# A change to a kernel

A Trainium2 kernel in raw Bass. Each change is traced through the code before it is run; then its result is given, and at the end why.

## The inputs

From the reference program:

~~~python
D_MODEL = 1024
BATCH = 1
SEQ = 128
DEPTH = 2
DEC_BATCH = 1
DEC_SEQ = 128
PAST_LEN = 128
GRID_W = 64
HEAD_DIM = 64
A_HEADS = 6
A_KV_HEADS = 2
A_GROUP = A_HEADS // A_KV_HEADS
WINDOW = 128
B_HEADS = 4
B_DK = 64
B_DV = 64
CHUNK = 64
F_BIAS = 3.0
C_HEADS = 6
C_Q_RANK = 256
C_KV_RANK = 128
C_NOPE = 64
C_ROPE = 32
C_QK = C_NOPE + C_ROPE
C_V = 64
A_Q = A_HEADS * HEAD_DIM
A_KV = A_KV_HEADS * HEAD_DIM
B_QK = B_HEADS * B_DK
B_V = B_HEADS * B_DV
C_OUT = C_HEADS * C_V
D_MIX = A_Q + B_V + C_OUT
IN_SIZES = (A_Q, A_KV, A_KV, B_QK, B_QK, B_V, B_V, 4 * B_HEADS, C_Q_RANK, C_KV_RANK, C_ROPE)
IN_SPLITS = tuple(sum(IN_SIZES[:i + 1]) for i in range(len(IN_SIZES) - 1))
D_IN = sum(IN_SIZES)
D_FF = 2816
N_EXPERTS = 8
TOP_K = 2
D_FF_EXPERT = 3584
N_DENSE = (DEPTH + 1) // 2
N_MOE = DEPTH // 2
Q_BLOCK = 128
ROPE_THETA = 10000.0
EPS = 1e-6
NEG_INF = -1e30
kernel_name = 'hybrid_diffusion_swa_mlstm_mla_step'
~~~

The reference program's inputs, by name, type and shape:

~~~text
x_prompt: float32 [1, 128, 1024]
x_sample: float32 [1, 128, 1024]
c: float32 [1, 1024]
cache_swa_k: float32 [1, 2, 128, 2, 64]
cache_swa_v: float32 [1, 2, 128, 2, 64]
cache_mla_ckv: float32 [1, 2, 128, 128]
cache_mla_krope: float32 [1, 2, 128, 32]
state_mlstm_C: float32 [1, 2, 2, 4, 64, 64]
state_mlstm_n: float32 [1, 2, 2, 4, 64]
state_mlstm_m: float32 [1, 2, 2, 4]
c_ctx: float32 [1024]
ada_w: float32 [2, 1024, 6144]
ada_b: float32 [2, 6144]
norm1_g: float32 [2, 1024]
norm2_g: float32 [2, 1024]
w_in: float32 [2, 1024, 2096]
a_qn_g: float32 [2, 64]
a_kn_g: float32 [2, 64]
a_sink: float32 [2, 6]
b_gate_b: float32 [2, 16]
b_hn_g: float32 [2, 64]
c_qa_g: float32 [2, 256]
c_kva_g: float32 [2, 128]
c_wuq: float32 [2, 256, 576]
c_wukv: float32 [2, 128, 768]
c_qn_g: float32 [2, 96]
c_kn_g: float32 [2, 96]
w_out: float32 [2, 1024, 1024]
ffn_w1: float32 [1, 1024, 2816]
ffn_w3: float32 [1, 1024, 2816]
ffn_w2: float32 [1, 2816, 1024]
moe_router: float32 [1, 1024, 8]
moe_w1: float32 [1, 8, 1024, 3584]
moe_w3: float32 [1, 8, 1024, 3584]
moe_w2: float32 [1, 8, 3584, 1024]
~~~

## The kernel

This version passes the check below. Parts that the changes do not touch are left out, as marked.

~~~python
import concourse.bass as bass
from concourse import mybir
from contextlib import ExitStack
import numpy as np
D = 1024
TOK = 128
DEPTH = 2
KD = D // 128
HD = 64
A_H, A_KV, A_G = 6, 2, 3
B_H = 4
C_H, C_NOPE, C_ROPE, C_V = 6, 64, 32, 64
# ... lines 13 to 16 left out
D_FF, N_EXP, D_FFE = 2816, 8, 3584
# ... lines 18 to 83 left out
def build_program(nc, I, O):
    f32, i32, u32, f32r = mybir.dt.float32, mybir.dt.int32, mybir.dt.uint32, mybir.dt.float32r
    ALU, ACT, AX = mybir.AluOpType, mybir.ActivationFunctionType, mybir.AxisListType
    ctx = ExitStack()
    with ctx:
        def sb(name, shape, dt=f32):
            return ctx.enter_context(nc.sbuf_tensor(name, shape, dt))
        def sem(name):
            return ctx.enter_context(nc.semaphore(name))
        ring = sb("ring", [128, N_SLOT, SLOT])
        x = sb("x", [128, 2, D])
        xr = sb("xr", [128, 2, D])
        xnT = sb("xnT", [128, 2, KD, TOK])
# ... lines 97 to 108 left out
        modT = sb("modT", [128, 4, KD, 2])
        modS = sb("modS", [128, 2, KD, 2])
        cT32 = sb("cT32", [128, KD, 32])
        ngT = sb("ngT", [128, 4 * KD])
        router = sb("router", [128, KD, N_EXP])
# ... lines 114 to 120 left out
        bias = sb("bias", [128, 2, 512])
# ... lines 122 to 127 left out
        MOD = nc.dram_tensor("gate_rows", (DEPTH, 2, 2, 2 * D), f32).ap()
        PS = ctx.enter_context(nc.psum_tensor("PS", [128, 8, 512], f32))
# ... lines 130 to 137 left out
        def bank(b, n=512, parts=128, a=0):
            return PS[0:parts, b, a:a + n]
        def banks(b, n, parts=128):
            return PS[0:parts, :, :].rearrange("p b n -> p (b n)")[:, b * 512:b * 512 + n]
        ident = K("ident")
        def to_all(column):
            return column.broadcast_to([column.shape[0], 128])
        ones = to_all(K("s_le_t")[:, 127:128])
# ... lines 146 to 148 left out
        xn_flat = xnT[:, :, :, :].rearrange("p s k t -> p (s k t)")
        hid_e = xn_flat[:, 0:FE]
        hid = [xn_flat[:, 0:512], xn_flat[:, 512:1024]]
        y_e = xn_flat[:, 1024:2048]
# ... lines 153 to 158 stand in the diff
        n_done = zeros[:, 0:1]
        row_x = sb("row_x", [128, 2, 2], i32)
        row_y = sb("row_y", [128, 2, 2], i32)
        XY = nc.dram_tensor("expert_rows", (2 * N_EXP + 1, 128, D), f32).ap()
        def num_(s):
            return xr[:, s, 0:520]
        def sig_(s):
            return xr[:, s, 520:776]
# ... lines 167 to 188 left out
        xe_hi = parts[:, 6 * SLOT:6 * SLOT + 1024].rearrange("p (k t) -> p k t", k=KD)
        xe_lo = parts[:, 6 * SLOT + 1024:7 * SLOT].rearrange("p (k t) -> p k t", k=KD)
        t_hi = parts[:, 7 * SLOT:7 * SLOT + FE]
        t_lo = parts[:, 7 * SLOT + FE:8 * SLOT]
        cols = {}
        at = 0
        for name, w in (("var", 18), ("rs", 18), ("tmp", 18), ("bits", 18), ("mx", 6), ("nm", 6), ("ls", 6), ("es", 6), ("sq", 6),
# ... lines 196 to 202 stand in the diff
        MFB = sb("MFB", [8, 3, 128])
        def c_(s, name, n=None):
            a, w = cols[name]
            return SM(s, a, n or w)
# ... lines 207 to 326 left out
        for f in range(N_FE):
            expert_order += [(kind, f, i) for kind in ("w1", "w3") for i in range(PIECES[f])]
            if f:
                expert_order += [("w2", f - 1, i) for i in range(PIECES[f - 1])]
        expert_order += [("w2", N_FE - 1, i) for i in range(PIECES[N_FE - 1])]
# ... lines 332 to 335 left out
        slot_full = [sem(f"slot_full{i}") for i in range(N_SLOT)]
        slot_used = sem("slot_used")
        hi_ready = sem("hi_ready")
        split_done = sem("split_done")
        first_in, x_in = sem("first_in"), sem("x_in")
        small_in = [sem(f"small_in{l}") for l in range(DEPTH)]
# ... lines 342 to 348 stand in the diff
        setup_T, c_ready, ng_ready, zeros_ready = sem("setup_T"), sem("c_ready"), sem("ng_ready"), sem("zeros_ready")
        names = ["modrow_ready", "turned", "mod_ready", "turned_out", "rows_h", "turned_h", "out_h", "mod_h",
                 "ssq_ready", "xr_ready", "xr_T", "xnT_a", "xnT_d", "x_done",
                 "h_ready",
                 "qkA_ready", "TA", "TA_ready", "SA", "nmA", "PA", "PTA", "PTA_a", "PTA_d", "OA", "oA",
                 "cn_ready", "TC", "TC_ready", "C_mm", "C_heads", "C_headsx", "C_sq", "qkC_ready", "TC1", "TC1_a",
                 "TC1_d", "TC2", "TC2_a", "SC", "nmC", "PC", "PTC", "PTC_a", "PTC_d", "OC", "oC",
                 "absf_ready", "log_ready", "lf_ready", "bc_T", "u_ready", "qkB_T", "uT_S", "run_ready", "M_mm",
# ... lines 357 to 363 stand in the diff
        Q = {n: sem(n) for n in names}
        def summed(eng, n, it=None):
# ... lines 366 to 368 left out
        def _(sp):
            for n, (_, pieces) in enumerate(loads):
# ... lines 371 to 373 left out
                elif m >= 0:
# ... lines 375 to 393 left out
            sp.wait_ge(Q["pass_ready"], 1)
# ... lines 395 to 397 left out
            for s, name in ((0, "y_prompt"), (1, "y_sample")):
                sp.wait_ge(Q["x_done"], 7 + s)
                sp.dma_start(O[name][0], x[:, s, :]).then_inc(y_out, 16)
            sp.wait_ge(y_out, 32)
# ... lines 402 to 407 left out
        def _(pool):
# ... lines 409 to 436 left out
            for l in range(DEPTH):
# ... lines 438 to 453 left out
                if l:
                    pool.wait_ge(Q["x_done"], 4)
                for j in range(2):
                    g = 3 * l + 1 + j
                    pool.wait_ge(Q["modrow_ready"], g + 1)
                    for s in range(2):
                        pool.dma_start(MOD[l, j, s, :].rearrange("(j c) -> j c", j=4), modrow[s:128:32, g % 2, :]).then_inc(mod_put, 16)
# ... lines 461 to 471 stand in the diff
                    pool.indirect_dma_start(XY.rearrange("b p c -> (b p) c"),
                                            bass.IndirectOffsetOnAxis(row_x[:, s, j:j + 1].bitcast(u32), 0),
                                            xr[:, s, :], None).then_inc(xe_put, 16)
            pool.wait_ge(xe_put, 16 * 4)
            pool.wait_ge(Q["pass_ready"], 1)
            last = pool.value_load(n_pass[0:1, 1:2], min_val=N_EXP - 1, max_val=2 * N_EXP - 1)
            with pool.Fori(0, last) as it:
                pool.wait_ge(Q["gather_mm"], it * 2 + 2)
                pool.dma_start(xr[:, 0, :], XY[bass.ds(it + 1, 1), :, :].rearrange("b p c -> p (b c)")).then_inc(xe_in, 16)
# ... lines 481 to 493 left out
        def _(pe):
            mm, tr = nc.tensor.matmul, nc.tensor.transpose
            def wait(name, v):
                pe.wait_ge(Q[name], v)
# ... lines 498 to 508 left out
            def T(out, src):
                k = src.shape[0]
                return tr(out, src, ident[0:k, 0:k])
            pe.wait_ge(first_in, 16 * N_FIRST)
            T(bank(0, 2 * KD), crow[:, :])
            T(bank(1, 4 * KD), ngrow[:, :]).then_inc(setup_T, 1)
# ... lines 515 to 582 left out
            def norm_T(l, j, s):
                wait("xr_ready", 4 * l + 2 * j + s + 1)
                for k in range(KD):
                    last = T(bank(4 * s + k // 4, 128, a=128 * (k % 4)), xr[:, s, 128 * k:128 * k + 128])
                last.then_inc(Q["xr_T"], 1)
            def norm_done(l, j, s):
                wait("xnT_a", 4 * l + 2 * j + s + 1)
                wait("xnT_d", 4 * l + 2 * j + s + 1)
# ... lines 591 to 603 left out
            def scores_softmax_out(l, s, X, qT, kT, v, n_kt):
# ... lines 605 to 611 left out
                last.then_inc(Q["S" + X], 1)
                yield
                wait("P" + X, u + 1)
# ... lines 615 to 617 left out
                last.then_inc(Q["PT" + X], 1)
                yield
                wait("PT" + X + "_a", u + 1)
                wait("PT" + X + "_d", u + 1)
# ... lines 622 to 627 left out
                last.then_inc(Q["O" + X], 1)
# ... lines 629 to 659 left out
            def group_B(l, s):
# ... lines 661 to 693 left out
                if s == 0:
# ... lines 695 to 698 left out
                    mm(out[:, :, 4:8], to_all(ident[:, 0:1]), m16[:, :, 4:8], start=True, stop=True).then_inc(Q["last_mm"], 1)
# ... lines 700 to 778 left out
            def out_proj(l, s):
# ... lines 780 to 782 left out
                last.then_inc(Q["o_T"], 1)
# ... lines 784 to 805 left out
            def dense_ffn():
# ... lines 807 to 841 left out
                norm_T(0, 1, 1)
# ... lines 843 to 851 left out
                    if f < N_FF - 1:
                        down(f - 1)
                down(N_FF - 2, (0,))
# ... lines 855 to 880 stand in the diff
                                last = mm(bank(2 + half, 128, a=128 * k), xr[:, s, a:a + 128], P[:, s, :],
                                          start=(s == 0), stop=(s == 1))
                        last.then_inc(Q["gather_mm"], 1)
                def take():
                    for half in range(2):
                        for k in range(4):
# ... lines 887 to 895 stand in the diff
                def expert(it, final):
                    def wait_it(name, per, v):
# ... lines 898 to 902 left out
                    def up(kind, f):
# ... lines 904 to 906 left out
                        per = KD // PIECES[f]
                        for i in range(PIECES[f]):
                            if f == 0 and kind == "w1" and i in (0, PIECES[0] // 2):
# ... lines 910 to 973 left out
            for l in range(DEPTH):
# ... lines 975 to 983 left out
                for i in range(10 if l else 0):
                    next(in0)
                    if i == 3:
                        norm_T(l, 0, 1)
# ... lines 988 to 993 left out
                norm_T(l, 1, 0)
                next(out1)
                next(out1)
# ... lines 997 to 1005 stand in the diff
        def _(act):
            A = nc.scalar.activation
            chain = [0]
            def wait(name, v):
                act.wait_ge(Q[name], v)
            def link(ins):
                chain[0] += 1
                ins.then_inc(act_chain, 1)
                act.wait_ge(act_chain, chain[0])
            for dst, src, s in ((crow[0:KD, :], I["c_ctx"].rearrange("(k p) -> k p", p=128), first_in),
                                (crow[KD:2 * KD, :], I["c"].rearrange("a (k p) -> (a k) p", p=128), first_in),
                                (cst[:, :], I["consts"], first_in),
                                (ngrow[0:2 * KD, :], I["norm1_g"].rearrange("l (k p) -> (l k) p", p=128), first_in),
                                (ngrow[2 * KD:4 * KD, :], I["norm2_g"].rearrange("l (k p) -> (l k) p", p=128), first_in),
                                (x[:, 0, :], I["x_prompt"][0], x_in), (x[:, 1, :], I["x_sample"][0], x_in)):
# ... lines 1021 to 1035 left out
            def c_parts():
                act.wait_ge(setup_T, 1)
                act.wait_ge(zeros_ready, 3)
                A(cT32[:, :, 0:2], bank(0, 2 * KD).rearrange("p (s k) -> p k s", s=2), ACT.Silu).then_inc(c_ready, 1)
            def split_hi(n):
                act.wait_ge(slot_full[n % N_SLOT], full_at[n])
                act.wait_ge(slot_used, hi_after[n] + 1)
                A(hi_part[n], slot(n), ACT.Copy).then_inc(hi_ready, 1)
# ... lines 1044 to 1060 left out
            def norm(l, j, s):
                nu = 4 * l + 2 * j + s
                if nu >= 2:
# ... lines 1064 to 1070 stand in the diff
                if nu < 2:
                    wait("mod_h", 1)
                else:
                    wait("mod_ready", 2 * l + j + 1)
                for k in range(4):
                    last = A(xnT[:, s, k, :], bank(4 * s, 128, a=128 * k), ACT.Identity,
                             scale=modS[:, j, k, s:s + 1], bias=modT[:, 2 * j, k, s:s + 1])
                last.then_inc(Q["xnT_a"], 1)
                if nu in (2, 3):
                    wait("xnT_a", nu + 1)
                    wait("o_T", 2)
                    act.wait_ge(out_sem[0], 16 * 4)
                    act.wait_ge(state_out[0], 16 * 3)
                    A(a_hi[:, 0:4, 128 * s:128 * s + 128], xnT[:, s, 0:4, :], ACT.Copy).then_inc(Q["xs_hi"], 1)
            def in_proj(l, s):
                for n in range(5):
# ... lines 1087 to 1089 left out
                    A(h[:, s, c0:c1], bank(in_bank(l, s, n), c1 - c0), ACT.Copy).then_inc(Q["h_ready"], 1)
                    yield
            def softmax(l, s, X, scale, n_kt):
                u = 2 * l + s
                wait("nm" + X, u + 1)
                p = R(s, SQ, 6 * n_kt * 128)
                w = 128 * n_kt
                for hi in range(6):
                    last = A(p[:, w * hi:w * hi + w], banks(4 * s + hi // 3 * 2, 3 * w)[:, w * (hi % 3):w * (hi % 3) + w], ACT.Exp,
                             bias=c_(s, "nm")[:, hi:hi + 1],
                             scale=scale if X == "A" else c_(s, "sq")[:, hi:hi + 1], accum_out=c_(s, "ls")[:, hi:hi + 1])
                if X == "A":
                    last = A(c_(s, "es"), c_(s, "es"), ACT.Exp)
                last.then_inc(Q["P" + X], 1)
                yield
                wait("PT" + X, u + 1)
                n = 512 * n_kt
                A(R(s, QK, n), banks(4 * s, n), ACT.Copy).then_inc(Q["PT" + X + "_a"], 1)
                yield
                yield
            def group_A(l, s):
# ... lines 1111 to 1113 left out
                A(R(s, QKT, n), banks(4 * s, n), ACT.Copy).then_inc(Q["TA_ready"], 1)
                yield
                yield from softmax(l, s, "A", HD ** -0.5, 1 + s)
            def gates_B(l, s):
# ... lines 1118 to 1120 left out
                A(expl, expl, ACT.Ln, bias=1.0).then_inc(Q["log_ready"], 1)
            def group_B(l, s):
                u = 2 * l + s
                wait("bc_T", u + 1)
                A(R(s, QKT, 512), bank(4 * s + 1), ACT.Copy).then_inc(Q["qkB_T"], 1)
# ... lines 1126 to 1132 left out
                A(sig_(s), h[:, s, BO:BO + 256], ACT.Exp, scale=-1.0).then_inc(Q["E_ready"], 1)
# ... lines 1134 to 1138 left out
                if s == 0:
# ... lines 1140 to 1142 left out
                    A(st[:, 260:520], bank(0, 260, 64), ACT.Copy).then_inc(Q["state_copied"], 1)
                yield
            def group_C(l, s):
# ... lines 1146 to 1148 left out
                A(R(s, QKT, 384 + 128 * s), bank(b0 + 3, 384 + 128 * s), ACT.Copy).then_inc(Q["TC_ready"], 1)
# ... lines 1150 to 1175 left out
                A(R(s, SQ, nh * 96), R(s, QK, nh * 96), ACT.Square).then_inc(Q["C_sq"], 1)
# ... lines 1177 to 1182 left out
                if s == 1:
                    wait("TC2", l + 1)
                    A(R(s, QKT + 2048, 256, 96), bank(b0, 256, 96), ACT.Copy, scale=gcol[:, l, 1:2]).then_inc(Q["TC2_a"], 1)
                yield from softmax(l, s, "C", C_QK ** -0.5, 1 + s)
            def out_proj(l, s):
                wait("o_T", 2 * l + s + 1)
                A(oT(s)[:, 0:512], bank(4 * s), ACT.Copy).then_inc(Q["oT_a"], 1)
# ... lines 1190 to 1204 left out
            def dense_ffn():
                act.wait_ge(zeros_ready, 4)
                for f in range(N_FF):
                    for b in range(3 * f, min(3 * f + 3, 2 * N_EXP + 1)):
                        act.dma_start(XY[b].rearrange("p (a c) -> p a c", a=8),
                                      zeros[:, :].unsqueeze(1).broadcast_to([128, 8, 128])).then_inc(zero_put, 16)
# ... lines 1211 to 1218 left out
                    split_hi(first["w2", f])
                    for s in range(2):
                        wait("hid_T", 2 * f + s + 1)
                        if f >= 2:
                            summed(act, first["w2", f - 2])
                        A(ft_hi[:, s, 256 * (f % 2):256 * (f % 2) + 256], bank(2 * (f % 2) + s, 256), ACT.Copy)\
                            .then_inc(Q["hT_hi"], 1)
                    if f + 2 < N_FF:
                        split_hi(first["up", f + 2, 0])
            def routing():
# ... lines 1229 to 1238 stand in the diff
                if not first:
                    act.wait_ge(slot_used, it * PER_EXPERT + (n - N_HI + 1))
                A(w_hi(j), slot(n), ACT.Copy).then_inc(hi_ready, 1)
            def expert_x(it):
                for half in range(2):
                    act.wait_ge(Q["gather_mm"], it * 2 + (half + 1))
                    A(xe_hi[:, 4 * half:4 * half + 4, :].rearrange("p k t -> p (k t)"), bank(2 + half), ACT.Copy)\
                        .then_inc(Q["xe_hi"], 1)
            def experts():
                act.wait_ge(Q["pass_ready"], 1)
                last = act.value_load(n_pass[0:1, 1:2], min_val=N_EXP - 1, max_val=2 * N_EXP - 1)
                expert_x(0)
                act.wait_ge(Q["zeroed"], 1)
                def expert(it, final):
                    def wait_it(name, per, v):
                        act.wait_ge(Q[name], it * per + v)
                    def turned(f):
# ... lines 1256 to 1258 left out
                        A(t_hi[:, 0:WIDE[f]], banks(6, WIDE[f]), ACT.Copy).then_inc(Q["e_hT_hi"], 1)
                    def silu(f):
# ... lines 1261 to 1263 left out
                        A(hid_e[:, 0:WIDE[f]], banks(0, WIDE[f]), ACT.Silu).then_inc(Q["e_silu"], 1)
                    for j, (kind, f, i) in list(enumerate(expert_order))[AHEAD:]:
# ... lines 1266 to 1268 left out
                        if j == AHEAD + 2:
                            act.wait_ge(slot_used, it * PER_EXPERT + W0)
                            act.wait_ge(y_put, it * 16 + 16)
                            A(y_e[:, 0:512], bank(4), ACT.Copy).then_inc(Q["y_a"], 1)
                        if final and j == AHEAD + 8:
                            act.wait_ge(y_put, last * 16 + 32)
                            A(n_done, ident[:, 0:1], ACT.Copy).then_inc(Q["y_all"], 1)
# ... lines 1276 to 1292 left out
                A(hotT, bank(2, 256), ACT.Copy).then_inc(Q["hotT_ready"], 1)
            modulation()
            ada = chunks(EARLY)
            for l in range(DEPTH):
# ... lines 1297 to 1308 left out
                if l == 1:
                    for i in range(KD + 1):
# ... lines 1311 to 1320 left out
                    expert_hi(0, 0, True)
                norm_out(l, 1, 0)
                if l == 0:
# ... lines 1324 to 1337 stand in the diff
        @block.vector
        def _(dve):
            v = nc.vector
            TT, TS, STT, RED = v.tensor_tensor, v.tensor_scalar, v.scalar_tensor_tensor, v.tensor_reduce
            chain = [0]
            def wait(name, n):
                dve.wait_ge(Q[name], n)
            def link(ins):
                chain[0] += 1
                ins.then_inc(dve_chain, 1)
                dve.wait_ge(dve_chain, chain[0])
# ... lines 1349 to 1369 left out
            v.memset(bias[:, :, :], 0.0).then_inc(zeros_ready, 1)
            v.memset(zeros[:, :], 0.0).then_inc(zeros_ready, 1)
            def gains():
                dve.wait_ge(setup_T, 1)
                v.tensor_copy(ngT[:, :], bank(1, 4 * KD)).then_inc(ng_ready, 1)
# ... lines 1375 to 1380 left out
            def rows_out(g):
                summed(dve, first["ada", g, KD - 1])
                dve.wait_ge(adab_in[g % 2], 32 * (g // 2 + 1) + (32 if g % 2 == 0 else 0))
                if g >= 2:
                    wait("turned", g - 1)
                    if (g - 2) % 3:
                        dve.wait_ge(gate_in, 32 * gates_by(g - 2))
                TT(modrow[:, g % 2, :], bank(ada_banks(g)[0]), bias[:, g % 2, :], ALU.add).then_inc(Q["modrow_ready"], 1)
            def first_out(half):
# ... lines 1390 to 1392 left out
                TT(modrow[:, 0, r], bank(6, 256), bias[:, 0, r], ALU.add).then_inc(Q["modrow_ready" if half else "rows_h"], 1)
# ... lines 1394 to 1401 left out
                STT(modS[:, 0, k, :], modT[:, 1, k, :], 1.0, gains_0, ALU.add, ALU.mult)\
                    .then_inc(Q["mod_ready" if half else "mod_h"], 1)
            def gates_by(g):
                return 2 * (g // 3) + g % 3
            def columns_out(g):
# ... lines 1407 to 1413 left out
                if i != 1:
# ... lines 1415 to 1417 left out
                    STT(modS[:, j, :, :], modT[:, 2 * j + 1, :, :], 1.0, gains_l, ALU.add, ALU.mult).then_inc(Q["mod_ready"], 1)
            def chunks(g):
                while True:
                    for _ in range(KD - 1):
# ... lines 1422 to 1433 left out
            def norm(l, j, s):
                nu = 4 * l + 2 * j + s
# ... lines 1436 to 1442 stand in the diff
                wait("mod_ready", 2 * l + j + 1)
                for k in range(4, KD):
                    last = TS(xnT[:, s, k, :], bank(4 * s + 1, 128, a=128 * (k - 4)),
                              modS[:, j, k, s:s + 1], modT[:, 2 * j, k, s:s + 1], ALU.mult, ALU.add)
                last.then_inc(Q["xnT_d"], 1)
                if nu in (2, 3):
                    wait("xnT_d", nu + 1)
                    wait("o_T", 2)
                    wait("xs_hi", s + 1)
                    t = slice(128 * s, 128 * s + 128)
                    link(v.tensor_copy(a_hi[:, 4:8, t], xnT[:, s, 4:8, :]))
                    TT(a_lo[:, :, t], xnT[:, s, :, :], a_hi[:, :, t].bitcast(f32), ALU.subtract).then_inc(Q["xs_ready"], 1)
            def rope(x_, out, cos, sin, n, half, tmp):
                x1, x2 = x_[:, :, 0:half], x_[:, :, half:2 * half]
                c = cos.unsqueeze(1).broadcast_to([128, n, half])
# ... lines 1458 to 1464 left out
            def softmax(l, s, X, scale, n_kt):
                u = 2 * l + s
                w = 128 * n_kt
                wait("S" + X, u + 1)
# ... lines 1469 to 1471 left out
                if X == "A":
# ... lines 1473 to 1475 left out
                    TS(c_(s, "nm"), c_(s, "mx"), -1.0, None, ALU.mult).then_inc(Q["nm" + X], 1)
                else:
                    STT(c_(s, "nm"), c_(s, "mx"), -1.0, c_(s, "sq"), ALU.mult, ALU.mult).then_inc(Q["nm" + X], 1)
                yield
                wait("P" + X, u + 1)
# ... lines 1481 to 1483 left out
                wait("PT" + X, u + 1)
                n, all_ = 512 * n_kt, 768 * n_kt
                v.tensor_copy(R(s, QK + n, all_ - n), banks(4 * s, all_)[:, n:all_]).then_inc(Q["PT" + X + "_d"], 1)
                yield
                wait("O" + X, u + 1)
                a = 0 if X == "A" else 640
                TT(o[:, s, a:a + 384].rearrange("p (h d) -> p h d", d=HD), bank(4 * s + 3, 384).rearrange("p (h d) -> p h d", d=HD),
                   c_(s, "rinv").unsqueeze(2).broadcast_to([128, 6, HD]), ALU.mult).then_inc(Q["o" + X], 1)
# ... lines 1492 to 1524 left out
            def gates_B(l, s):
                wait("h_ready", 10 * l + 5 * s + 4)
                link(TT(c_(s, "g16"), h[:, s, BG:BG + 16], G(l, "b_gate_b"), ALU.add))
                STT(two(s, "absf"), gates_of(s, 1), -1.0, gates_of(s, 1), ALU.mult, ALU.max).then_inc(Q["absf_ready"], 1)
# ... lines 1529 to 1532 left out
            def log_gates_B(l, s):
                wait("log_ready", 2 * l + s + 1)
                STT(two(s, "lf"), gates_of(s, 1), 0.0, two(s, "expl"), ALU.min, ALU.subtract).then_inc(Q["lf_ready"], 1)
# ... lines 1536 to 1639 left out
            def group_C(l, s):
# ... lines 1641 to 1659 left out
                TS(c_(s, "sq"), r[:, 0:6], C_QK ** -0.5, None, ALU.mult)
# ... lines 1661 to 1663 left out
                last = TS(R(s, QKT + 1024, 512, 96), banks(4 * s, n, 96)[:, 1024:1536], gcol[:, l, 2 * s + 1:2 * s + 2], None, ALU.mult)
                if s == 1:
                    last = TS(R(s, QKT + 1536, 512, 96), banks(4 * s, n, 96)[:, 1536:2048], gcol[:, l, 1:2], None, ALU.mult)
# ... lines 1667 to 1669 left out
            def residual(l, j, s, n, src, tmp):
                xs = x[:, s, 512 * n:512 * n + 512]
                link(TT(tmp, src, gate[:, s, j, 512 * n:512 * n + 512], ALU.mult))
                last = TT(xs, xs, tmp, ALU.add)
# ... lines 1674 to 1679 stand in the diff
                wait("o_T", 2 * l + s + 1)
                v.tensor_copy(oT(s)[:, 512:1024], bank(4 * s + 1)).then_inc(Q["oT_d"], 1)
                yield
                for _ in range(4):
                    yield
            def residuals(l, s):
                for n in range(2):
                    if n == 0:
                        dve.wait_ge(gate_in, 32 * gates_by(3 * l + 1))
# ... lines 1689 to 1706 left out
            def dense_ffn():
                for f in range(N_FF):
# ... lines 1709 to 1723 left out
                    if f + 1 < N_FF:
                        split_lo(first["w2", f])
                for s in range(2):
                    if s == 0:
                        wait("down_mm", 1)
                    else:
                        summed(dve, first["w2", N_FF - 1])
                    for n in range(2):
                        if s == 0 and n == 0:
                            dve.wait_ge(gate_in, 32 * gates_by(2))
                        residual(0, 1, s, n, bank(4 + 2 * s + n), hid[0])
            def routing():
                def two(name, n):
# ... lines 1737 to 1745 stand in the diff
                for s in range(2):
                    last = v.max_index(c_(s, "i8").bitcast(u32), c_(s, "v8"), c_(s, "lg"))
                v8 = two("v8", 2)
                TT(two("e2", 1), v8[:, :, 1:2], v8[:, :, 0:1], ALU.subtract).then_inc(Q["gap_ready"], 1)
                wait("gap_ready", 1)
                link(v.tensor_copy(two("if", 2), two("i8", 2).bitcast(u32)))
                iota8 = K("iota8").unsqueeze(1).broadcast_to([128, 2, N_EXP])
                i1, i2 = two("if", 1), two("if", 2)[:, :, 1:2]
                TT(two("eq", 8), iota8, i2.broadcast_to([128, 2, N_EXP]), ALU.is_equal)
                link(TT(two("sel", 8), iota8, i1.broadcast_to([128, 2, N_EXP]), ALU.is_equal))
                wait("gap_exp", 1)
                link(TS(two("w1", 1), two("e2", 1), 1.0, None, ALU.add))
# ... lines 1758 to 1779 stand in the diff
                    dve.wait_ge(slot_used, it * PER_EXPERT + (W0 + j - 3 + 1))
                TT(w_lo(j, 3), slot(W0 + j), w_hi(j).bitcast(f32), ALU.subtract).then_inc(split_done, 1)
            def expert_x(it):
                for half in range(2):
                    dve.wait_ge(Q["xe_hi"], it * 2 + (half + 1))
                    k = slice(4 * half, 4 * half + 4)
                    TT(xe_lo[:, k, :].rearrange("p k t -> p (k t)"), bank(2 + half),
                       xe_hi[:, k, :].rearrange("p k t -> p (k t)").bitcast(f32), ALU.subtract).then_inc(Q["xe_ready"], 1)
            def experts():
                posm, pj, rj, gap = [small[:, :, cols[n][0]:cols[n][0] + cols[n][1]] for n in ("posm", "pj", "rj", "gap")]
                one, both = [small[:, :, cols[n][0]:cols[n][0] + 8] for n in ("eq", "sel")]
# ... lines 1791 to 1793 left out
                RED(pj[:, :, 0], both, AX.X, ALU.add)
                link(RED(pj[:, :, 1], one, AX.X, ALU.add))
                link(TT(pj[:, :, 0], pj[:, :, 0], pj[:, :, 1], ALU.subtract))
                TS(gap, pj, TOK - 0.5, float(N_EXP * TOK - TOK), ALU.is_gt, ALU.mult)
# ... lines 1798 to 1804 stand in the diff
                last = dve.value_load(n_pass[0:1, 1:2], min_val=N_EXP - 1, max_val=2 * N_EXP - 1)
                expert_x(0)
                def last_rows():
                    link(TS(c_(0, "ssq"), c_(0, "cnt"), float(N_EXP * TOK), -float(TOK), ALU.mult, ALU.add))
                    link(TS(pj, rj, c_(0, "ssq"), None, ALU.subtract))
                    link(TS(gap, pj, -0.5, None, ALU.is_lt))
                    link(STT(rj, rj, float(TOK), gap, ALU.add, ALU.mult))
                    v.tensor_copy(row_y[:, :, :], rj).then_inc(Q["rows_y"], 1)
                def last_sum(i):
                    s = i // 4
                    ys, zs = got[s]
                    if i % 4 == 0:
                        dve.wait_ge(gate_in, 32 * gates_by(5))
# ... lines 1818 to 1831 left out
                def expert(it, final):
# ... lines 1833 to 1838 left out
                    def gated(f):
                        wait_it("e_silu", N_FE, f + 1)
                        summed(dve, W0 + expert_at["w3", f, PIECES[f] - 1], it)
                        TT(hid_e[:, 0:WIDE[f]], hid_e[:, 0:WIDE[f]], banks(2, WIDE[f]), ALU.mult).then_inc(Q["e_hid"], 1)
# ... lines 1843 to 1883 left out
                for n in range(2):
                    a = slice(512 * n, 512 * n + 512)
                    for s in range(2):
                        wait("back_mm", 2 * n + s + 1)
                        ins = TT(x[:, s, a], x[:, s, a], bank(2 * s + n), ALU.add)
                        if n == 1:
                            ins.then_inc(Q["x_done"], 1)
            modulation()
            ada = chunks(EARLY)
            for l in range(DEPTH):
                if l == 1:
                    norm(l, 0, 0)
                norm_out(l, 0, 0)
                if l == 1:
                    norm(l, 0, 1)
                norm_out(l, 0, 1)
                if l == 1:
                    for i in range(KD + 1):
# ... lines 1902 to 1907 left out
                mixer(l, ada)
                dve.wait_ge(state_out[l], 16 * 3)
# ... lines 1910 to 1915 stand in the diff
                    if l == 0:
                        split_lo(first["up", 0, j])
# ... lines 1918 to 1928 stand in the diff
                    experts()
INPUTS = ['x_prompt', 'x_sample', 'c', 'cache_swa_k', 'cache_swa_v', 'cache_mla_ckv', 'cache_mla_krope',
          'state_mlstm_C', 'state_mlstm_n', 'state_mlstm_m', 'c_ctx', 'ada_w', 'ada_b', 'norm1_g', 'norm2_g', 'w_in',
          'a_qn_g', 'a_kn_g', 'a_sink', 'b_gate_b', 'b_hn_g', 'c_qa_g', 'c_kva_g', 'c_wuq', 'c_wukv', 'c_qn_g',
          'c_kn_g', 'w_out', 'ffn_w1', 'ffn_w3', 'ffn_w2', 'moe_router', 'moe_w1', 'moe_w3', 'moe_w2']
OUTPUTS = [("y_prompt", (1, TOK, D)), ("y_sample", (1, TOK, D)),
# ... lines 1935 to 1950 left out
~~~

## The check

Each version is built for the chip and then run in the instruction-level simulator with its race detector on. The run must end, and the outputs must be finite and agree with the reference within bounds. A version can fail by a data race, a semaphore race, a deadlock, NaN or inf, wrong values, a read of memory that it has not written, or a refusal by the build. The simulator fills memory that was never written with NaN and refuses most reads of bytes that still belong to an earlier tile.

## Change 1, to the kernel above

~~~diff
--- before.py
+++ after.py
@@ -153,6 +153,8 @@
         y_gated = [y_e, hid_e]
         hot = bias[:, 0, 0:256].rearrange("p (s t) -> p s t", s=2)
         hotT = bias[:, 0, 256:512]
+        g_row = bias[:, :, :].rearrange("p a c -> p (a c)")
+        scale_row, shift_row = o[:, 0, :], o[:, 1, :]
         hot_2 = bias[:, 1, 0:256].rearrange("p (s t) -> p s t", s=2)
         got = [(o[:, 0, :], modrow[:, :, :].rearrange("p a c -> p (a c)")), (o[:, 1, :], xr[:, 1, :])]
         zeros = sb("zeros", [128, 128])
@@ -196,7 +198,7 @@
                         ("g16", 16), ("absf", 8), ("expl", 8), ("lf", 8), ("m16", 16), ("u", 8), ("em", 8), ("a", 8),
                         ("mo", 8), ("ws", 8), ("lg", 8), ("v8", 8), ("i8", 8), ("if", 2), ("sel", 8),
                         ("gap", 2), ("pj", 2), ("rj", 2), ("eq", 8), ("posm", 8),
-                        ("ssq", 1), ("e2", 1), ("w1", 1), ("w2", 1), ("cnt", 1), ("rinv", 6)):
+                        ("ssq", 1), ("e2", 1), ("w1", 1), ("w2", 1), ("cnt", 1), ("rinv", 6), ("tr", 8)):
             cols[name] = (at, w)
             at += w
         assert at <= 288
@@ -342,7 +344,7 @@
         adab_in = [sem(f"adab_in{i}") for i in range(2)]
         out_sem = [sem("out_sem0"), sem("out_sem1")]
         state_out = [sem("state_out0"), sem("state_out1")]
-        y_out, mod_put, gate_in = sem("y_out"), sem("mod_put"), sem("gate_in")
+        y_out, mod_put, gate_in, rowmod_in = sem("y_out"), sem("mod_put"), sem("gate_in"), sem("rowmod_in")
         zero_put, xe_put, xe_in, y_put = sem("zero_put"), sem("xe_put"), sem("xe_in"), sem("y_put")
         y_got = [sem("y_got0"), sem("y_got1")]
         dve_chain, act_chain = sem("dve_chain"), sem("act_chain")
@@ -357,7 +359,7 @@
                  "Earg_ready", "E_ready", "last_mm", "WT_ready", "ws_arg", "ws_ready", "kw_ready", "num_mm",
                  "state_copied", "num_read", "o_T", "oT_a", "oT_d",
                  "up_mm", "down_mm", "silu_ready", "hid_ready", "hid_T", "hT_hi", "hT_ready", "xs_hi", "xs_ready",
-                 "xn_T", "xn_a", "xn_d", "logits_mm", "gap_ready", "gap_exp", "sel_ready", "pos_mm", "pass_ready",
+                 "xn_T", "xn_a", "xn_d", "x_half", "x_T", "xs1_a", "xs1_d", "logits_mm", "cnt_mm", "cnt_read", "gap_ready", "gap_exp", "sel_ready", "pos_mm", "pass_ready",
                  "P_ready", "rows_ready", "gather_mm", "xe_hi", "xe_ready", "e_silu", "e_hid", "e_T", "e_hT_hi", "e_hT",
                  "y_a", "y_d", "y_all", "zeroed", "rows_y", "hot_ready", "hot_T", "hotT_ready", "y_half",
                  "y_last", "back_mm"]
@@ -461,11 +463,16 @@
                     pool.wait_ge(mod_put, 32 * (2 * l + j + 1))
                     for s in range(2):
                         pool.dma_start(gate[:, s, j, :], MOD[l, j, s:s + 1, D * j:D * j + D].broadcast_to([128, D])).then_inc(gate_in, 16)
+            pool.wait_ge(Q["o_T"], 3)
+            pool.dma_start(scale_row, MOD[1, 1, 1:2, 0:D].broadcast_to([128, D])).then_inc(rowmod_in, 16)
+            pool.dma_start(g_row, I["norm2_g"][1:2, :].broadcast_to([128, D])).then_inc(rowmod_in, 16)
+            pool.wait_ge(Q["o_T"], 4)
+            pool.dma_start(shift_row, MOD[1, 0, 1:2, D:2 * D].broadcast_to([128, D])).then_inc(rowmod_in, 16)
             pool.wait_ge(zero_put, 16 * (2 * N_EXP + 1))
             pool.dma_start(XY[0, :, 0:128], zeros[:, :]).then_inc(y_put, 16)
             pool.wait_ge(y_put, 16)
             pool.wait_ge(Q["rows_ready"], 1)
-            pool.wait_ge(Q["xn_a"], 2)
+            pool.wait_ge(Q["xn_a"], 1)
             pool.wait_ge(Q["xn_d"], 2)
             for s in range(2):
                 for j in range(2):
@@ -855,26 +862,49 @@
                 turn(N_FF - 1)
                 down(N_FF - 2, (1,))
                 down(N_FF - 1)
-            def logits(s):
-                norm_done(1, 1, s)
+            def logits_0():
+                norm_done(1, 1, 0)
                 for k in range(KD):
-                    last = mm(bank(4 * s + 2, N_EXP), xnT[:, s, k, :], router[:, k, :],
+                    last = mm(bank(2, N_EXP), xnT[:, 0, k, :], router[:, k, :], start=(k == 0), stop=(k == KD - 1))
+                last.then_inc(Q["logits_mm"], 1)
+            def raw_T(half):
+                if half == 0:
+                    wait("x_half", 1)
+                else:
+                    wait("x_done", 6)
+                for k in range(4):
+                    a = 512 * half + 128 * k
+                    last = T(bank(4 + half, 128, a=128 * k), x[:, 1, a:a + 128])
+                last.then_inc(Q["x_T"], 1)
+            def shift_logits():
+                for k in range(KD):
+                    last = mm(bank(2, N_EXP, a=N_EXP), to_all(modT[:, 2, k, 1:2]), router[:, k, :],
                               start=(k == 0), stop=(k == KD - 1))
                 last.then_inc(Q["logits_mm"], 1)
+            def raw_logits():
                 for k in range(KD):
-                    last = T(bank(4 * s + k // 4, 128, a=128 * (k % 4)), xnT[:, s, k, :])
+                    if k == 0:
+                        wait("xs1_a", 1)
+                    elif k == 4:
+                        wait("xs1_d", 1)
+                    last = mm(bank(6, N_EXP), xnT[:, 1, k, :], router[:, k, :], start=(k == 0), stop=(k == KD - 1))
+                last.then_inc(Q["logits_mm"], 1)
+            def back_T():
+                for k in range(KD):
+                    last = T(bank(k // 4, 128, a=128 * (k % 4)), xnT[:, 0, k, :])
                 last.then_inc(Q["xn_T"], 1)
             def routing():
                 wait("sel_ready", 1)
                 sel = [c_(0, "sel"), c_(1, "sel")]
                 mm(bank(3, 8), K("s_lt_t"), sel[0], start=True, stop=True)
                 mm(bank(3, 8, a=8), K("s_lt_t"), sel[1], start=True, stop=False)
-                mm(bank(3, 8, a=8), ones, sel[0], start=False, stop=True)
+                mm(bank(3, 8, a=8), ones, sel[0], start=False, stop=True).then_inc(Q["pos_mm"], 1)
                 mm(bank(3, 8, a=16), ones, sel[0], start=True, stop=False)
-                mm(bank(3, 8, a=16), ones, sel[1], start=False, stop=True).then_inc(Q["pos_mm"], 1)
+                mm(bank(3, 8, a=16), ones, sel[1], start=False, stop=True).then_inc(Q["cnt_mm"], 1)
             def experts():
                 def gather():
                     for half in range(2):
+                        wait("xn_d", half + 1)
                         for k in range(4):
                             for s in range(2):
                                 a = 512 * half + 128 * k
@@ -887,9 +917,9 @@
                             a = 512 * half + 128 * k
                             last = T(bank(2 + half, 128, a=128 * k), xr[:, 0, a:a + 128])
                         last.then_inc(Q["gather_mm"], 1)
-                wait("xn_a", 2)
-                wait("xn_d", 2)
+                wait("xn_a", 1)
                 wait("P_ready", 1)
+                wait("cnt_read", 1)
                 gather()
                 wait("pass_ready", 1)
                 last = pe.value_load(n_pass[0:1, 1:2], min_val=N_EXP - 1, max_val=2 * N_EXP - 1)
@@ -997,9 +1027,12 @@
                 if l == 0:
                     dense_ffn()
                 else:
-                    logits(0)
-                    norm_T(l, 1, 1)
-                    logits(1)
+                    raw_T(0)
+                    logits_0()
+                    raw_T(1)
+                    shift_logits()
+                    raw_logits()
+                    back_T()
                     routing()
                     experts()
         @block.scalar
@@ -1064,7 +1097,14 @@
                     wait("x_done", nu - 1)
                 elif nu == 0:
                     act.wait_ge(x_in, 32)
-                A(xr[:, s, :], x[:, s, :], ACT.Square, accum_out=c_(s, "ssq")).then_inc(Q["ssq_ready"], 1)
+                A(g_row if nu == 7 else xr[:, s, :], x[:, s, :], ACT.Square, accum_out=c_(s, "ssq"))\
+                    .then_inc(Q["ssq_ready"], 1)
+            def raw_out():
+                wait("x_T", 1)
+                wait("mod_ready", 4)
+                for k in range(4):
+                    last = A(xnT[:, 1, k, :], bank(4, 128, a=128 * k), ACT.Copy, scale=modS[:, 1, k, 1:2])
+                last.then_inc(Q["xs1_a"], 1)
             def norm_out(l, j, s):
                 nu = 4 * l + 2 * j + s
                 wait("xr_T", nu + 1)
@@ -1229,10 +1269,9 @@
                 wait("gap_ready", 1)
                 a = cols["e2"][0]
                 A(small[:, :, a:a + 1], small[:, :, a:a + 1], ACT.Exp).then_inc(Q["gap_exp"], 1)
-                rows_back(1)
-            def rows_back(s):
-                wait("xn_T", s + 1)
-                A(xr[:, s, 0:512], bank(4 * s), ACT.Copy).then_inc(Q["xn_a"], 1)
+            def rows_back():
+                wait("xn_T", 1)
+                A(xr[:, 0, :], banks(0, 1024), ACT.Copy).then_inc(Q["xn_a"], 1)
             def expert_hi(it, j, first=False):
                 n = W0 + j
                 act.wait_ge(slot_full[n % N_SLOT], it * FULL_PER_EXPERT + (filled[n % N_SLOT] + 16 * (j // N_SLOT + 1)))
@@ -1324,14 +1363,14 @@
                     dense_start()
                 else:
                     expert_hi(0, 1, True)
+                    raw_out()
                 norm(l, 1, 1)
-                if l == 1:
-                    rows_back(0)
-                norm_out(l, 1, 1)
                 if l == 0:
+                    norm_out(l, 1, 1)
                     dense_ffn()
                     exp_ln_table()
                 else:
+                    rows_back()
                     routing()
                     nc.scalar.preload_act_table(ACT.Silu)
                     experts()
@@ -1436,7 +1475,22 @@
                 wait("ssq_ready", nu + 1)
                 link(TS(c_(s, "var", 1), c_(s, "ssq"), 1.0 / D, EPS, ALU.mult, ALU.add))
                 r = rsqrt(s, 1)
-                TS(xr[:, s, :], x[:, s, :], r, None, ALU.mult).then_inc(Q["xr_ready"], 1)
+                if nu < 7:
+                    TS(xr[:, s, :], x[:, s, :], r, None, ALU.mult).then_inc(Q["xr_ready"], 1)
+            def row_scale():
+                dve.wait_ge(rowmod_in, 16 * 3)
+                link(STT(scale_row, scale_row, 1.0, g_row, ALU.add, ALU.mult))
+            def rows_1(n, scaled):
+                a = slice(512 * n, 512 * n + 512)
+                if scaled:
+                    return STT(xr[:, 1, a], xr[:, 1, a], c_(1, "rs", 1), shift_row[:, a], ALU.mult, ALU.add)
+                return TT(xr[:, 1, a], x[:, 1, a], scale_row[:, a], ALU.mult)
+            def raw_out():
+                wait("x_T", 2)
+                wait("mod_ready", 4)
+                for k in range(4, KD):
+                    last = TS(xnT[:, 1, k, :], bank(5, 128, a=128 * (k - 4)), modS[:, 1, k, 1:2], None, ALU.mult)
+                last.then_inc(Q["xs1_d"], 1)
             def norm_out(l, j, s):
                 nu = 4 * l + 2 * j + s
                 wait("xr_T", nu + 1)
@@ -1674,6 +1728,9 @@
                 if n == 1:
                     last.then_inc(Q["x_done"], 1)
                     wait("x_done", 4 * l + 2 * j + s + 1)
+                elif (l, j, s) == (1, 0, 1):
+                    last.then_inc(Q["x_half"], 1)
+                    wait("x_half", 1)
                 else:
                     link(last)
             def out_proj(l, s):
@@ -1737,9 +1794,10 @@
                     a = cols[name][0]
                     return small[:, :, a:a + n]
                 wait("logits_mm", 2)
-                for s in range(2):
-                    last = v.tensor_copy(c_(s, "lg"), bank(4 * s + 2, N_EXP))
-                link(last)
+                v.tensor_copy(c_(0, "lg"), bank(2, N_EXP))
+                link(v.tensor_copy(c_(1, "tr"), bank(2, N_EXP, a=N_EXP)))
+                wait("logits_mm", 3)
+                link(STT(c_(1, "lg"), bank(6, N_EXP), c_(1, "rs", 1), c_(1, "tr"), ALU.mult, ALU.add))
                 for s in range(2):
                     last = v.max(c_(s, "v8"), c_(s, "lg"))
                 link(last)
@@ -1758,22 +1816,23 @@
                 link(v.reciprocal(two("w1", 1), two("w1", 1)))
                 link(TT(two("w2", 1), two("w1", 1), two("e2", 1), ALU.mult))
                 TT(two("sel", 8), two("sel", 8), two("eq", 8), ALU.add).then_inc(Q["sel_ready"], 1)
-                rows_back(1)
+                link(rows_1(1, False))
+                rows_1(0, True).then_inc(Q["xn_d"], 1)
                 wait("sel_ready", 1)
                 wait("pos_mm", 1)
-                RED(c_(0, "cnt"), bank(3, 8, a=16), AX.X, ALU.max)
                 posm = two("posm", 8)
                 link(STT(posm, bank(3, 16).rearrange("p (s e) -> p s e", s=2), 1.0, two("sel", 8), ALU.add, ALU.mult))
                 link(TS(posm, posm, -1.0, None, ALU.add))
                 for s in range(2):
                     last = TS(P[:, s, :], K("iota"), c_(s, "posm")[:, 0:1], None, ALU.is_equal)
                 last.then_inc(Q["P_ready"], 1)
+                wait("cnt_mm", 1)
+                RED(c_(0, "cnt"), bank(3, 8, a=16), AX.X, ALU.max).then_inc(Q["cnt_read"], 1)
+                rows_1(1, True).then_inc(Q["xn_d"], 1)
+                wait("cnt_read", 1)
                 link(TS(c_(0, "cnt"), c_(0, "cnt"), float(TOK), 1.0, ALU.is_gt, ALU.add))
                 link(TS(n_pass[:, 1:2], c_(0, "cnt"), float(N_EXP), -1.0, ALU.mult, ALU.add))
                 v.tensor_copy(n_pass[:, 0:1], c_(0, "cnt")).then_inc(Q["pass_ready"], 1)
-            def rows_back(s):
-                wait("xn_T", s + 1)
-                v.tensor_copy(xr[:, s, 512:1024], bank(4 * s + 1)).then_inc(Q["xn_d"], 1)
             def expert_lo(it, j, first=False):
                 dve.wait_ge(hi_ready, it * PER_EXPERT + (N_SPLIT + j + 1))
                 if not first:
@@ -1798,7 +1857,7 @@
                 link(STT(rj, chosen, float(TOK), pj, ALU.mult, ALU.add))
                 link(TT(rj, rj, gap, ALU.add))
                 v.tensor_copy(row_x[:, :, :], rj).then_inc(Q["rows_ready"], 1)
-                wait("xn_a", 2)
+                wait("xs1_a", 1)
                 v.memset(banks(4, 1024), 0.0).then_inc(Q["zeroed"], 1)
                 wait("zeroed", 1)
                 wait("pass_ready", 1)
@@ -1910,6 +1969,8 @@
                 out1 = out_proj(l, 1)
                 next(out1)
                 norm(l, 1, 0)
+                if l == 1:
+                    row_scale()
                 norm_out(l, 1, 0)
                 left = residuals(l, 1)
                 for j in range(2):
@@ -1918,11 +1979,12 @@
                     else:
                         expert_lo(0, j, True)
                     next(left)
+                if l == 1:
+                    link(rows_1(0, False))
+                    raw_out()
                 norm(l, 1, 1)
-                if l == 1:
-                    rows_back(0)
-                norm_out(l, 1, 1)
                 if l == 0:
+                    norm_out(l, 1, 1)
                     dense_ffn()
                 else:
                     routing()
~~~

### Trace

1. Hunks in order.
- Names: `g_row` = all of `bias`; `scale_row`, `shift_row` = `o[:, 0]`, `o[:, 1]`.
- `cols` gains `tr` (8).
- Semaphores `rowmod_in`, `x_half`, `x_T`, `xs1_a`, `xs1_d`, `cnt_mm`, `cnt_read`.
- Pool: three row DMAs; its `xn_a` wait drops to 1.
- PE: `logits` becomes `logits_0` (bank 2), `raw_T` (banks 4, 5), `shift_logits` (bank 2, columns 8:16), `raw_logits` (bank 6), `back_T` (banks 0, 1); `pos_mm` moves forward two matmuls in bank 3; gather waits change.
- ACT: Square at nu=7 goes to `g_row`; `raw_out`; `rows_back` takes both banks.
- DVE: `row_scale`, `rows_1`, `raw_out`, `x_half`, new logits combination, later count reduction; memset of banks 4, 5 waits `xs1_a`.

2. Space: the widths are 72 + 30 + 80 + 50 + 22 + 11 = 265; with `tr` 273, below the assert's 288. The row views reuse existing tensors.

3. Row DMAs. Can `g_row` overwrite a bias still being read? Pool has passed `modrow_ready` 6, incremented by the DVE add that reads the last bias. `o[:, 0]` is written after `o_T` 3, `o[:, 1]` after 4, so the PE transposes of both are over. MOD was completed by `mod_put` 128. Group 4 holds gate and shift, group 5 scale and gate, since `gate` takes `D * j:D * j + D`. Hence `MOD[1, 1, 1:2, 0:D]` is the scale and `MOD[1, 0, 1:2, D:2 * D]` the shift. Closed.

4. Does `row_scale` deadlock at `rowmod_in` 48? DVE's `next(out1)` has already waited for `o_T` 4. Its next call, `norm_out(1,1,0)`, needs `mod_ready` 4 from DVE itself, so group 5 was issued earlier. Three DMAs of 16 give 48 exactly. Closed.

5. ACT writes junk into `g_row` at nu=7. Could DVE still read it? ACT waits for `x_done` 6, which DVE raises after the linked `row_scale`. Later uses of `bias` (`hot`) follow DVE's wait for `ssq_ready` 8. Closed.

6. Circular waits around the raw path. ACT does `expert_hi(0, 1, True)` and then waits `x_T` 1. DVE's j=0 trip needs the first high part, its j=1 trip the second; both precede ACT's wait. The n=0 residual raises `x_half`, PE fills bank 4, and `logits_0` needs `xnT_a` 7 and `xnT_d` 7, already issued. Then `x_done` 6 releases bank 5 and `x_T` reaches 2. DVE's `raw_out` raises `xs1_d`. No cycle appears. The bodies of `residuals` and `out_proj` are partly left out; the former `norm` call right after the two `next(left)` shows both halves are finished there.

7. Values. The raw transpose times `modS[:, 1, k, 1:2]`, multiplied by router and then by `rs`, plus shift times router, equals the old logits. The rows are x·scale, then ·rs + shift. `rsqrt` is left out; its returned columns fit the name `rs`, and the verdict does not rest on that. ACT.Copy with a per-partition scale already occurs with `gcol`. The broadcast of `modT` as stationary operand has the form of `ones`.

8. xr writers. `rows_1(0, False)` is linked, its scaled second pass comes later; `rows_1(1, False)` is linked before `rows_1(1, True)`. Gather half 0 waits `xn_d` 1 and half 1 waits 2; the Pool scatter waits 2. Row 0 comes complete from ACT with `xn_a` 1. All readers are covered.

9. Banks 2 and 6. DVE reads bank 2 after `logits_mm` 2, when PE has left it for bank 6, and reads bank 6 after 3. `shift_logits` uses start=True in bank 2: the Trainium skill's PSUM page says this clears bits, not data, so columns 0:8 survive. Banks 4, 5: ACT's read is fenced by `xs1_a`, and DVE's own reads of bank 5 raise `xs1_d`, which PE waits for before it raises `logits_mm` 3, and DVE waits for that before the memset. Closed.

10. Bank 3. PE now issues:
`mm(bank(3, 8, a=8), ones, sel[0], start=False, stop=True).then_inc(Q["pos_mm"], 1)`
followed by two matmuls into `bank(3, 8, a=16)`, the last with `cnt_mm`.
DVE does `wait("pos_mm", 1)` and then `STT(posm, bank(3, 16)...)`, reading bank 3 columns 0:16. `wait("cnt_mm", 1)` stands only after `P_ready`. Does anything order the STT against the two later matmuls? PE waits for nothing between them, and DVE waits only for the third matmul. Before the change `pos_mm` sat on the fifth matmul and closed this. The bytes are disjoint (0:16 against 16:24), but all 128 partitions of one bank are shared. The Trainium skill's PSUM page says a TensorE write and a VectorE read in the same bank and quadrant collide even at disjoint columns, and that semaphores must guard by bank.

11. Can timing hide it? Between `sel_ready` and the wait DVE runs two 512-wide passes, which probably outlast the five small matmuls. That is no semaphore relation: PE may be late, and a detector working from ordering finds the pair open. The gather side is closed, as `cnt_read` precedes the writes of bank 3.

12. Weighing: data paths, counts and waits hold elsewhere. The single fault is the unordered bank 3 pair, PE's count matmuls against DVE's `posm` read, present in program order on every schedule though perhaps not overlapping in time. The forecast is a PSUM bank conflict reported as a data race; the remaining doubt is that the bytes differ and DVE usually arrives late.

Verdict before the run: it fails with a data race (chance of passing: 31 in 100).

### Result

The version failed with a data race.

~~~text
PsumBankConflict: PSUM bank conflict (core 0): DVE READ(PS) and the earlier PE WRITE(PS) both use PSUM bank 3, partitions 0-31, and nothing orders them: the earlier instruction is PE instruction #1931 and engine DVE is only synchronized with PE instructions through #1929.
Prior Instruction I-3285 :  PE Matmult out=[dt.float32@PS_set+1552:[[4096, 128], [1, 8]]] in=[dt.float32@small_set+512:[[576, 128], [1, 8]], dt.float32@cst_set+255:[[1000, 128], [0, 128]]] start_tensor_calc=False stop_tensor_calc=True tile_size=(128, 128) tile_position=(0, 0)  update:S[cnt_mm]++1
Current Instruction I-7363 : DVE TensorScalarPtr wait:S[pos_mm]>=1 out=[dt.float32@small_set+246:[[576, 128], [288, 2], [1, 8]]] in=[dt.float32@PS_set+1536:[[4096, 128], [1, 16]], 1, dt.float32@small_set+224:[[576, 128], [288, 2], [1, 8]]] op0=AluOpType.add reverse0=False op1=AluOpType.mult reverse1=False apply_transpose=False is_tensor_scalar_addr=False is_scalar_tensor_tensor=True is_tensor_tensor_scan=False negate_second_output=False  update:S[dve_chain]++1
~~~

## Trying a fix

Step 10 found it. `PS_set+1552` is bank 3, column 16: the `cnt_mm` matmul, PE #1931. DVE's `posm` STT reads from 1536, columns 0:16, with `pos_mm` covering PE only through #1929. Moving the counts to bank 6 separates them and keeps `pos_mm` early.

~~~diff
--- before.py
+++ after.py
@@ -900,6 +900,6 @@
                 mm(bank(3, 8, a=8), K("s_lt_t"), sel[1], start=True, stop=False)
                 mm(bank(3, 8, a=8), ones, sel[0], start=False, stop=True).then_inc(Q["pos_mm"], 1)
-                mm(bank(3, 8, a=16), ones, sel[0], start=True, stop=False)
-                mm(bank(3, 8, a=16), ones, sel[1], start=False, stop=True).then_inc(Q["cnt_mm"], 1)
+                mm(bank(6, 8, a=16), ones, sel[0], start=True, stop=False)
+                mm(bank(6, 8, a=16), ones, sel[1], start=False, stop=True).then_inc(Q["cnt_mm"], 1)
             def experts():
                 def gather():
@@ -1828,5 +1828,5 @@
                 last.then_inc(Q["P_ready"], 1)
                 wait("cnt_mm", 1)
-                RED(c_(0, "cnt"), bank(3, 8, a=16), AX.X, ALU.max).then_inc(Q["cnt_read"], 1)
+                RED(c_(0, "cnt"), bank(6, 8, a=16), AX.X, ALU.max).then_inc(Q["cnt_read"], 1)
                 rows_1(1, True).then_inc(Q["xn_d"], 1)
                 wait("cnt_read", 1)
~~~

Bank 6 is free for the counts: DVE's linked read of the logits there precedes `sel_ready`, on which PE waits. `cnt_mm` guards the reduction, and PE waits for `cnt_read` before any expert work reuses the bank. `P_ready` still guards bank 3 before the gather. No count or space total changes. The remaining risk is a second fault later in the run, in the row scatter or in left-out expert lines; passing is more likely. Chance of passing: 86 in 100.

The patched version passed the check.

The run confirms that bank 6 keeps the counts away from the `posm` read, with every other wait and count holding in the simulator; the patched version was not run on a chip. The patch cures the fault: it adds no wait, keeps `pos_mm` early and gives up no part of the change, only eight more columns of bank 6. Putting `pos_mm` back on the last matmul would also order the pair, but it would take back the early increment.

## Why change 1 failed

The rule that decides the case is in the Trainium skill's PSUM page and in the check's message: two engines on one bank and quadrant need an order between them, even at disjoint columns. Before the change `pos_mm` on the last matmul gave it. If the accesses overlapped in time on a chip, the run could end with an error status and the read could return wrong data. DVE's two 512-column passes first make that overlap less likely but do not order it.

The trace in hindsight. The forecast of the trace was right, and step 10 decided it. The message also supports the offsets of step 2 as far as `posm`: `sel` lies at 224 and `posm` at 246. The result settles the doubt of steps 11 and 12: neither disjoint bytes nor a probably late DVE satisfies the checker. Step 6 rests partly on the left-out bodies of `residuals` and `out_proj`, and step 7 on the left-out `rsqrt`; the patched version keeps those parts, and its pass supports them in the simulator.

To carry over. When a semaphore increment moves to an earlier matmul in a sequence, check each later matmul that it no longer covers against the consumer's access: if both use the same PSUM bank and quadrant, some other wait must order them, even when the columns are disjoint.
